# A change to a kernel

A Trainium2 kernel in raw Bass. Each change is traced through the code before it is run; then its result is given, and at the end why.

## The inputs

From the reference program:

~~~python
D_MODEL = 1024
BATCH = 1
SEQ = 1024
DEPTH = 2
N_MIXERS = 4
NORM_EPS = 1e-6
ROPE_THETA = 10000.0
LIN_CHUNK = 64
ATTN_BLOCK = 128
HGRN_EXPAND = 128
HGRN_HEADS = D_MODEL // HGRN_EXPAND
HGRN_DK = HGRN_EXPAND
HGRN_DV = D_MODEL // HGRN_HEADS
GLA_HEADS = 4
GLA_KEY_DIM = D_MODEL // 2
GLA_VALUE_DIM = D_MODEL
GLA_DK = GLA_KEY_DIM // GLA_HEADS
GLA_DV = GLA_VALUE_DIM // GLA_HEADS
GLA_GATE_RANK = 16
GLA_GATE_NORMALIZER = 16.0
RET_HEADS = 8
RET_DK = D_MODEL // RET_HEADS
RET_DV = 2 * D_MODEL // RET_HEADS
MLA_HEADS = 8
MLA_Q_LORA = 384
MLA_KV_LORA = 128
MLA_NOPE = 128
MLA_ROPE = 64
MLA_V = 128
MLA_QK = MLA_NOPE + MLA_ROPE
FFN_HIDDEN = -(-8 * D_MODEL // (3 * 256)) * 256
kernel_name = "hybrid_hgrn2_gla_retnet_mla_trunk"
~~~

The reference program's inputs, by name, type and shape:

~~~text
x: float32 [1, 1024, 1024]
positions: int32 [1, 1024]
norm_mix: float32 [2, 1024]
norm_ffn: float32 [2, 1024]
hgrn_w_in: float32 [1, 1024, 4096]
hgrn_g_norm: float32 [1, 128]
hgrn_w_out: float32 [1, 1024, 1024]
hgrn_lb_logits: float32 [3, 1024]
gla_w_in: float32 [1, 1024, 3088]
gla_w_gk_up: float32 [1, 16, 512]
gla_b_gk: float32 [1, 512]
gla_g_norm: float32 [1, 256]
gla_w_out: float32 [1, 1024, 1024]
ret_w_in: float32 [0, 1024, 6144]
ret_w_out: float32 [0, 2048, 1024]
mla_w_in: float32 [0, 1024, 576]
mla_g_q_lora: float32 [0, 384]
mla_g_kv_lora: float32 [0, 128]
mla_w_uq: float32 [0, 384, 1536]
mla_w_ukv: float32 [0, 128, 2048]
mla_g_qnorm: float32 [0, 192]
mla_g_knorm: float32 [0, 192]
mla_w_out: float32 [0, 1024, 1024]
ffn_w_gate_up: float32 [2, 1024, 5632]
ffn_w_down: float32 [2, 2816, 1024]
~~~

## The kernel

This version passes the check below. Parts that the changes do not touch are left out, as marked.

~~~python
from contextlib import ExitStack
import concourse.bass as bass
from concourse import mybir
ALU = mybir.AluOpType
ACT = mybir.ActivationFunctionType
F32 = mybir.dt.float32
F32R = mybir.dt.float32r
U8 = mybir.dt.uint8
P = 128
EPS = 1e-6
class Tile:
    def __init__(self, c, m=0, i=0):
        self.c, self.m, self.i = c, m, i
    def plus(self, k):
        return Tile(self.c + k, self.m, self.i)
    def count(self, k):
        return self.c + k + (self.i * self.m if self.m else 0)
    def slot(self):
        return self.c % 2
    def landed(self):
        return 16 * (self.c // 2 + 1) + (self.i * (8 * self.m) if self.m else 0)
# ... lines 22 to 28 stand in the diff
        self.rs = sem("xn_rs")
        self.dg = sem("xn_dg")
        self.bc = sem("xn_bc")
        self.ready = sem("xn_ready")
class MixerSignals:
    def __init__(self, sem, prefix):
# ... lines 35 to 42 left out
        self.level = sem(prefix + "level")
        self.decayed = sem(prefix + "decayed")
        self.merged = sem(prefix + "merged")
        self.vt = sem(prefix + "vt")
        self.vn = sem(prefix + "vn")
        self.kt_t = sem(prefix + "kt_t")
        self.kt_c = sem(prefix + "kt_c")
        self.u = sem(prefix + "u")
        self.states = sem(prefix + "states")
# ... lines 52 to 60 stand in the diff
        self.gs = sem(prefix + "gs")
        self.gated = sem(prefix + "gated")
        self.r_hi = sem(prefix + "r_hi")
        self.r_lo = sem(prefix + "r_lo")
class MlpSignals:
    def __init__(self, sem, prefix):
# ... lines 67 to 69 left out
        self.r_hi = sem(prefix + "r_hi")
        self.r_lo = sem(prefix + "r_lo")
def trunk(nc, x, norm_mix, norm_ffn, hgrn_w_in, hgrn_g_norm, hgrn_w_out, hgrn_lb_logits,
          gla_w_in, gla_w_gk_up, gla_b_gk, gla_g_norm, gla_w_out, ffn_w_gate_up, ffn_w_down, out):
    T, D = x.shape[1], x.shape[2]
    DT = D // P
    NC = T // P
    HALF = T // 2
    HH = D // P
    GH = 4
# ... lines 80 to 84 left out
    LEVELS = 7
# ... lines 86 to 89 left out
    with ctx:
# ... lines 91 to 93 left out
        at = [base]
        def place(name, shape, dt=F32, offset=None):
            nbytes = 1
            for s in shape[1:]:
                nbytes *= s
            nbytes *= 1 if dt == U8 else 4
            if offset is None:
                offset = at[0]
                at[0] += (nbytes + 31) // 32 * 32
            return nc.alloc_sbuf_tensor_at(name, shape, dt, offset=offset)
        xT = place("xT", [P, DT, T])
        h_hi = place("h_hi", [P, DT, T], F32R)
        h_lo = place("h_lo", [P, DT, T], F32R)
        w_raw = place("w_raw", [P, 2, 8, P])
        w_hi = place("w_hi", [P, 2, 8, P], F32R)
        w_lo = place("w_lo", [P, 2, 8, P], F32R)
# ... lines 110 to 123 stand in the diff
        r_hi = place("r_hi", [P, DT, T], F32R, s_at)
        ident = place("ident", [P, P])
        ones = place("ones", [P, P])
        cols = place("cols", [P, 64])
        mask = place("mask", [P, LEVELS, P // 2], U8)
# ... lines 129 to 134 stand in the diff
        rows = z[0:63, 0, 0:P]
        used = at[0] - base
        assert at[0] <= nc.sbuf_usable_end, (at[0], nc.sbuf_usable_end)
        arena = ctx.enter_context(nc.sbuf_tensor("arena", [P, used + 64], U8))
        MIX, FFN, LOGIT, HG, GG, BG = 0, 16, 32, 56, 57, 59
        pp = ctx.enter_context(nc.psum_tensor("pp", [P, 4, HALF], F32))
        pa = ctx.enter_context(nc.psum_tensor("pa", [P, 2, HALF], F32))
        pb = ctx.enter_context(nc.psum_tensor("pb", [P, 2, HALF], F32))
        def sem(name):
            return ctx.enter_context(nc.semaphore(name))
# ... lines 145 to 147 left out
        const, cols_t, cols_ready, lb_step, lb_exp, nb_ready, mask_step = (sem("const"), sem("cols_t"), sem("cols_ready"),
                                                                 sem("lb_step"), sem("lb_exp"), sem("nb_ready"), sem("mask_step"))
        x_turned, x_stored, x_sq = sem("x_turned"), sem("x_stored"), sem("x_sq")
        xn = NormSignals(sem)
        out_t, out_c, out_done = sem("out_t"), sem("out_c"), [sem("out_done0"), sem("out_done1")]
        mh, mg = MixerSignals(sem, "h_"), MixerSignals(sem, "g_")
        zf, zs, f_part = sem("zf"), sem("zs"), sem("f_part")
        ff = [MlpSignals(sem, f"ff{l}_") for l in range(2)]
        def halves(ap):
            return ap.rearrange("p (k t) -> p k t", k=2)
        def tok(ap):
            return ap.rearrange("p (c t) -> p c t", c=NC)
        def pair(t):
            return pp[:, 2 * t.slot():2 * t.slot() + 2, :]
        def rms2():
            return halves(rms_x[:, :])
# ... lines 164 to 170 stand in the diff
        vnH = vn[:, 0:NC * P].rearrange("p (c v) -> p c v", c=NC)
        vnG = vn[:, :].rearrange("p (c v) -> p c v", c=NC)
        ktc = tok(kt[:, :])
        def wcols(w, k0, n, col, width=P):
# ... lines 175 to 179 left out
        FFN_TILES = 2 * FT + 3 * DT
        N_GK = N_F0 + FFN_TILES
        N_G = N_GK + 1
# ... lines 183 to 251 left out
        def _(pe):
# ... lines 253 to 285 left out
            def level(m, h, j):
                b = 1 << j
                pe.wait_ge(m.decayed, h * STEPS + (1 + 2 * j))
                pe.wait_ge(m.merged, h * 8 + max(1, j))
                qv = qp[:, :].rearrange("p (c k s) -> p c k s", c=NC, s=2 * b)[:, :, :, b:]
                for c in range(NC):
                    mm = pe.matmul(pa[:, j % 2, c * 64:(c + 1) * 64].rearrange("p (k s) -> p k s", s=b),
                                   ks[:, c * P:(c + 1) * P], qv[:, c], start=True, stop=True)
                mm.then_inc(m.level, 1)
            def turn_keys(m, h):
                pe.wait_ge(m.decayed, h * STEPS + STEPS)
                for bank in (1, 0):
                    pe.wait_ge(m.merged, h * 8 + (7 if bank else 8))
                    if bank == 1 and m is mh:
                        pe.wait_ge(m.vn, h * 2 + 1)
                    if bank == 0 and m is mh:
                        pe.wait_ge(m.vn, h * 2 + 2)
                    for c in range(4 * bank, 4 * bank + 4):
                        mm = pe.transpose(pa[:, bank, (c % 4) * P:(c % 4 + 1) * P],
                                          ks[:, c * P:(c + 1) * P], ident[:, :])
                    mm.then_inc(m.kt_t, 1)
            def updates(h):
                pe.wait_ge(mh.kt_c, h * 2 + 2)
                for bank in (1, 0):
                    cs = range(4, 7) if bank else range(0, 4)
                    for c in cs:
                        mm = pe.matmul(pa[:, bank, (c % 4) * P:(c % 4 + 1) * P], ktc[:, c, :], vnH[:, c, :],
                                       start=True, stop=True)
                    mm.then_inc(mh.u, 1)
            def updates_g(h, part):
                pe.wait_ge(mg.kt_c, h * 2 + 2)
                for q in range(2):
                    if part:
                        pe.wait_ge(mg.states, h * 7 + 2 * (q + 1))
                    for c in (4 * part + 2 * q, 4 * part + 2 * q + 1):
                        if c < 7:
                            mm = pe.matmul(pa[:, 1 - q, (c % 2) * 256:(c % 2 + 1) * 256], ktc[:, c, :],
                                           vnG[:, c, :], start=True, stop=True)
                    mm.then_inc(mg.u, 1)
# ... lines 325 to 329 left out
            def inter(m, h, st):
                pe.wait_ge(m.states, h * 7 + 7)
                for c in range(1, NC):
# ... lines 333 to 347 stand in the diff
            pe.transpose(pp[:, 0, 0:63], rows, ident[0:63, 0:63]).then_inc(cols_t, 1)
            for c in range(NC):
                pe.wait_ge(x_in[c], 16)
                ps = pb if c % 2 else pa
                if c >= 2:
                    pe.wait_ge(x_stored, c - 1)
                for d in range(DT):
                    mm = pe.transpose(ps[:, d // 4, (d % 4) * P:(d % 4 + 1) * P], o[:, c, d * P:(d + 1) * P],
                                      ident[:, :])
                mm.then_inc(x_turned, 1)
            pe.wait_ge(cols_ready, 1)
            def h_ready(norm):
# ... lines 360 to 374 stand in the diff
                    pe.wait_ge(mh.merged, h * 8 + (7 if bank else 8))
                    if bank == 1:
                        pe.wait_ge(evac, zi_count(h))
                    for c in range(4 * bank, 4 * bank + 4):
                        mm = pe.transpose(pa[:, bank, (c % 4) * P:(c % 4 + 1) * P], z[:, 0, c * P:(c + 1) * P],
                                          ident[:, :])
                    mm.then_inc(mh.vt, 1)
            def zi_count(h):
                return 3 if isinstance(h, int) and h == 0 else h * 4 + 2
            def h_intra(h, later):
                if later:
                    pe.wait_ge(mh.onorm, h)
                else:
                    pe.wait_ge(xn.ready, 1)
# ... lines 389 to 399 stand in the diff
                    1: [lambda: level(mh, p, 6)], 3: [lambda: turn_values(p)],
                    5: [lambda: turn_keys(mh, p)], 7: [lambda: updates(p)]})
                tile(t.plus(1), h_hi, h_lo, slots={
                    1: [lambda: h_intra(p, later)], 3: [lambda: inter(mh, p, lambda c: stH[:, c, :])],
                    7: [lambda: h_stats(p)]})
                tile(t.plus(2), h_hi, h_lo, slots={
                    3: [lambda: h_spread(p), lambda: diagonal(mh, h)],
                    5: [lambda: level(mh, h, 0)], 7: [lambda: level(mh, h, 1)]})
# ... lines 408 to 416 stand in the diff
            for j in range(2, 6):
                level(mh, 0, j)
            hgrn(Tile(N_H + 3), 1, False)
            with pe.Fori(2, HH) as h:
# ... lines 421 to 443 stand in the diff
                    pe.wait_ge(evac, d_done + (N_END - DT))
                    if not first:
                        pe.wait_ge(out_c, d_done - 1)
                    for c in range(NC):
                        mm = pe.transpose(pa[:, c // 4, (c % 4) * P:(c % 4 + 1) * P],
                                          z[:, par, c * P:(c + 1) * P], ident[:, :])
                    mm.then_inc(out_t, 1)
                return emit
            def split_ready(m, order):
                def ready(k, at_k):
                    pe.wait_ge(m.r_lo, at_k + 1)
# ... lines 455 to 478 stand in the diff
                        pe.wait_ge(xn.ms, 3)
# ... lines 480 to 486 stand in the diff
                    mm.then_inc(zf, 1)
                return emit
            def g_turn_values(h, j):
                for bank in (0, 1):
                    if j == 0:
                        pe.wait_ge(evac, N_G + 1 if isinstance(h, int) and h == 0 else h * 6 + (N_G - 1))
                        if not (isinstance(h, int) and h == 0):
                            pe.wait_ge(mg.states, h * 7)
                            pe.wait_ge(mg.ms, h)
                    else:
                        pe.wait_ge(evac, N_G + 2 if isinstance(h, int) and h == 0 else h * 6 + N_G)
                        pe.wait_ge(mg.vn, h * 4 + bank + 1)
                    for c in range(4 * bank, 4 * bank + 4):
                        mm = pe.transpose(pa[:, bank, (c % 4) * P:(c % 4 + 1) * P], z[:, j, c * P:(c + 1) * P],
                                          ident[:, :])
                    mm.then_inc(mg.vt, 1)
# ... lines 503 to 505 left out
            def g_intra(h, j, later=True):
                if j == 0 and later:
                    pe.wait_ge(mg.onorm, h * 2)
                elif j == 0:
                    pe.wait_ge(zs, 5 * GH)
                if j == 1:
                    pe.wait_ge(mg.o_out, h * 2 + 1)
# ... lines 513 to 525 stand in the diff
                        {1: [lambda: level(mg, h, 3)], 3: [lambda: level(mg, h, 4)],
                         5: [lambda: level(mg, h, 5)], 7: [lambda: level(mg, h, 6)]})
            def gla(t, h, later):
# ... lines 529 to 548 stand in the diff
            for part in (a, b):
                for k in (1, 3, 5, 7):
                    for emit in part[k]:
                        emit()
            gla(Tile(N_G + 4), 1, False)
            with pe.Fori(2, GH) as h:
                gla(Tile(N_G - 2, 6, h), h, True)
# ... lines 556 to 568 stand in the diff
        def _(act):
            def split(t):
                act.wait_ge(landed[t.slot()], t.landed())
                if not (t.m == 0 and t.c < 2):
                    act.wait_ge(tile_done, t.count(-1))
                act.activation(w_hi[:, t.slot(), :, :], w_raw[:, t.slot(), :, :], ACT.Copy).then_inc(hi_ready, 1)
            def step(t):
                split(t.plus(2))
# ... lines 577 to 600 left out
            def keys_copy(m, h, first):
                if not first:
                    act.wait_ge(m.bc, h)
                for q, bank in enumerate((1, 0)):
                    act.wait_ge(m.kt_t, h * 2 + q + 1)
                    act.activation(kt[:, bank * HALF:(bank + 1) * HALF], pa[:, bank, :], ACT.Copy).then_inc(m.kt_c, 1)
            def values_copy(h, first):
                if not first:
                    act.wait_ge(mh.o_done, h)
                for q, bank in enumerate((1, 0)):
# ... lines 611 to 621 stand in the diff
            def sigmoid(t, slot, done):
                act.wait_ge(evac, t.count(1))
                act.activation(sg[:, :], z[:, slot, :], ACT.Sigmoid).then_inc(done, 1)
            def hgrn(t, h, first, gate=True):
# ... lines 626 to 630 left out
                if not first:
                    act.wait_ge(mh.q_ready, h)
# ... lines 633 to 639 stand in the diff
                step(t.plus(2))
                if not first:
# ... lines 642 to 648 left out
            last = HH - 1
            values_copy(last, False)
            keys_copy(mh, last, False)
# ... lines 652 to 658 stand in the diff
                        act.wait_ge(*w)
                    act.activation(r_hi[:, k, :], o[:, k, :], ACT.Copy).then_inc(m.r_hi, 1)
            def to_x(n0, norm=None, final=False, skip_last=False):
                def one(t, d):
                    step_t = not (final and t.m == 0 and t.c + 2 >= N_END)
                    if step_t:
                        step(t)
                    if norm is not None:
# ... lines 667 to 677 stand in the diff
                        if not (isinstance(d, int) and d < 2):
                            act.wait_ge(out_done[par], (d - par) * 8)
                        stage = (sg if par == 0 else aux)[:, :]
                        act.activation(halves(stage), pa[:, :, :], ACT.Copy).then_inc(out_c, 1)
                        act.wait_ge(out_c, d + 1)
                        dst = out[0].rearrange("(c p) d -> p c d", p=P)[:, :, bass.ds(d * P, P)]
# ... lines 684 to 700 left out
            def mlp(l, n0, norm):
                for f0, k, n, nd, end in ffn_starts(n0):
                    def pair_(t, i, f0=f0):
# ... lines 704 to 708 left out
                        dst = r_hi[:, i, :] if isinstance(i, int) else r_hi[:, bass.ds(i, 1), :].rearrange("p a t -> p (a t)")
# ... lines 710 to 714 left out
                    with act.Fori(lead, k) as i:
                        pair_(Tile(n, 2, i), i)
# ... lines 717 to 723 stand in the diff
                f = o[:, 4 + h, :]
                act.activation(halves(sg[:, :]), ps, ACT.Abs, bias=cols[:, BG + h:BG + h + 1]).then_inc(zs, 1)
                act.wait_ge(zs, 5 * h + 1)
                act.activation(sg[:, :], sg[:, :], ACT.Exp, scale=-1.0).then_inc(zs, 1)
                act.wait_ge(zs, 5 * h + 2)
                act.activation(sg[:, :], sg[:, :], ACT.Ln, bias=1.0).then_inc(zs, 1)
# ... lines 730 to 733 left out
                act.wait_ge(zs, 5 * h + 5)
                act.activation(sg[:, :], sg[:, :], ACT.Exp, scale=-1.0 / 16).then_inc(mg.sig_f, 1)
            store_rms(2)
            act.wait_ge(nb_ready, 1)
            step(Tile(N_GK))
            step(Tile(N_G))
# ... lines 740 to 747 stand in the diff
                for bank in (0, 1):
# ... lines 749 to 760 stand in the diff
                sigmoid(t, j, mg.sig_g)
            def gla(t, h):
# ... lines 763 to 779 left out
            with act.Fori(2, GH) as h:
                gla(Tile(N_G - 2, 6, h), h)
            keys_copy(mg, GH - 1, False)
            step(Tile(N_GO - 2))
            act.wait_ge(mg.gated, 2 * GH - 1)
            sigmoid(Tile(N_GO - 2), 0, mg.sig_g)
            g_out(GH - 1, 0)
            step(Tile(N_GO - 1))
            g_out(GH - 1, 1)
            split_out(mg, [0, 1, 2, 4, 5], {0: [(mg.gated, 2 * GH - 1)]})
            act.wait_ge(mg.gated, 2 * GH)
            sigmoid(Tile(N_GO - 1), 1, mg.sig_g)
            split_out(mg, [3, 6, 7], {3: [(mg.bc, GH)], 6: [(mg.gated, 2 * GH)], 7: [(mg.gated, 2 * GH + 1)]})
            to_x(N_GO, norm=3)
            mlp(1, N_F1, 3)
            for par in range(2):
                act.wait_ge(out_done[par], 16 * DT // 2)
        @block.vector
# ... lines 798 to 804 stand in the diff
            dve.wait_ge(lb_step, 1)
            dve.tensor_tensor(lbt[:, 4, :], lbt[:, 3, :], lg[:, 2], ALU.max).then_inc(lb_step, 1)
            dve.wait_ge(lb_step, 2)
            dve.tensor_tensor(lbt[:, 0:3, :], lg, lbt[:, 4:5, :].to_broadcast([P, 3, HH]),
                              ALU.subtract).then_inc(lb_step, 1)
# ... lines 810 to 816 left out
            dve.tensor_tensor(lbt[:, 4, :], lbt[:, 0, :], lbt[:, 3, :], ALU.mult).then_inc(lb_step, 1)
            dve.wait_ge(lb_step, 7)
            dve.tensor_scalar(lbt[:, 5, :], lbt[:, 4, :], -1.0, 1.0, ALU.mult, ALU.add).then_inc(lb_step, 1)
            dve.tensor_scalar(nbg[:, :], cols[:, BG:BG + GH], -1.0, None, ALU.mult).then_inc(nb_ready, 1)
            for c in range(NC):
                dve.wait_ge(x_turned, c + 1)
# ... lines 823 to 835 stand in the diff
                                         dyn(h_hi, d).bitcast(F32), ALU.mult, ALU.subtract).then_inc(xn.lo, 1)
# ... lines 837 to 842 stand in the diff
                dve.tensor_tensor(halves(dst), pair(t), rms2(), ALU.mult).then_inc(evac, 1)
            def gate_of(m, h):
                return fg[:, 0:T] if m is mh else dyn(o, h + 4)
            def decay0(m, h):
                dve.wait_ge(m.diag, h + 1)
                dve.tensor_tensor(qp[:, :], qp[:, :], gate_of(m, h), ALU.mult).then_inc(m.decayed, 1)
# ... lines 849 to 866 left out
            def merge(m, h, j):
                b = 1 << j
                dst = sc[:, :, :].rearrange("p c (k s) -> p c k s", s=2 * b)[:, :, :, b:]
                src = pa[:, j % 2, :].rearrange("p (c k s) -> p c k s", c=NC, s=b)
# ... lines 871 to 875 left out
            def states(m, h, st, width):
# ... lines 877 to 879 left out
                for c in range(7):
# ... lines 881 to 886 left out
                    src = pa[:, bank, (c % per) * width:(c % per + 1) * width]
# ... lines 888 to 893 left out
            def mean_sq(m, h, count, dv):
                dve.wait_ge(m.stats, count)
                dve.tensor_scalar(ms[:, :], pa[:, 1, 0:NC], 1.0 / dv, EPS, ALU.mult, ALU.add).then_inc(m.ms, 1)
# ... lines 897 to 900 left out
            def hgrn(t, h, first):
# ... lines 902 to 918 left out
                if not first:
                    mean_sq(mh, p, h, P)
                dve.wait_ge(mh.sig_q, h + 1)
# ... lines 922 to 928 stand in the diff
                merge_diag(mh, h, first)
                level_done(mh, h, 0)
# ... lines 931 to 940 left out
            last = HH - 1
# ... lines 942 to 945 left out
            def split_out(m, order, first):
                for at_k, k in enumerate(order):
                    dve.wait_ge(m.r_hi, first + at_k + 1)
                    dve.tensor_tensor(r_lo[:, k, :], o[:, k, :], r_hi[:, k, :].bitcast(F32),
                                      ALU.subtract).then_inc(m.r_lo, 1)
# ... lines 951 to 964 stand in the diff
                    dve.wait_ge(tile_done, t.count(1))
                    xs = dyn(xT, d)
                    if final:
                        par = t.slot() ^ (n0 % 2)
                        if not (isinstance(d, int) and d < 2):
                            dve.wait_ge(out_t, d - 1)
                        dve.tensor_tensor(halves(z[:, par, :]), halves(xs), pair(t), ALU.add).then_inc(evac, 1)
                    else:
                        dve.tensor_tensor(halves(xs), halves(xs), pair(t), ALU.add).then_inc(evac, 1)
# ... lines 974 to 979 stand in the diff
                    one(Tile(n0, 2, i), i * 2)
                    one(Tile(n0 + 1, 2, i), i * 2 + 1)
# ... lines 982 to 1019 left out
            queries(Tile(N_G + 2), 0)
            keys(Tile(N_G + 3))
# ... lines 1022 to 1035 stand in the diff
                keys(t.plus(3))
                g_levels(t, h, False)
                dve.wait_ge(mg.vt, h * 4 + 4)
# ... lines 1039 to 1042 left out
                level_done(mg, h, 6)
            with dve.Fori(1, GH) as h:
                gla(Tile(N_G - 2, 6, h), h)
# ... lines 1046 to 1056 stand in the diff
            mlp(1, N_F1, 3)
        @block.gpsimd
        def _(pool):
            def dyn(ten, k):
                return ten[:, k, :] if isinstance(k, int) else ten[:, bass.ds(k, 1), :].rearrange("p a t -> p (a t)")
            pool.memset(ones[:, :], 1.0).then_inc(const, 1)
            pool.wait_ge(const, 1)
# ... lines 1064 to 1069 stand in the diff
                src = ones[:, 0:64].rearrange("p (k s) -> p k s", s=b)
                pool.affine_select(m0, src, [[-2 * b, 64 // b], [0, b]], ALU.is_ge, 0.0, base=0,
# ... lines 1072 to 1083 left out
            def step(t):
                split(t.plus(2))
# ... lines 1086 to 1092 left out
            def block_gates(m, h):
                for j in range(7):
                    if j:
                        pool.wait_ge(m.blocks, h * 7 + j)
                    src = (fg[:, 0:T] if m is mh else dyn(o, h + 4)) if j == 0 else fg[:, goff(j):goff(j) + (T >> j)]
                    src = src.rearrange("p (k two) -> p k two", two=2)
                    pool.tensor_tensor(fg[:, goff(j + 1):goff(j + 1) + (T >> (j + 1))].unsqueeze(2),
                                       src[:, :, 0:1], src[:, :, 1:2], ALU.mult).then_inc(m.blocks, 1)
# ... lines 1101 to 1123 left out
            def to_x(n0, final=False):
                pairs = DT // 2 - (1 if final else 0)
                with pool.Fori(0, pairs) as i:
                    step(Tile(n0, 2, i))
                    step(Tile(n0 + 1, 2, i))
# ... lines 1129 to 1146 left out
            def gla_forget(h):
                pool.wait_ge(mg.sig_f, h + 1)
                pool.tensor_tensor(o[:, 4 + h, :], o[:, 4 + h, :], sg[:, :], ALU.mult).then_inc(f_part, 1)
            step(Tile(N_GK))
# ... lines 1151 to 1163 stand in the diff
                power(mg.ms, h, mg.rs)
                step(t.plus(2))
# ... lines 1166 to 1199 left out
~~~

## The check

Each version is built for the chip and then run in the instruction-level simulator with its race detector on. The run must end, and the outputs must be finite and agree with the reference within bounds. A version can fail by a data race, a semaphore race, a deadlock, NaN or inf, wrong values, a read of memory that it has not written, or a refusal by the build. The simulator fills memory that was never written with NaN and refuses most reads of bytes that still belong to an earlier tile. The race detector takes semaphore waits and drains, with what follows from them, as order. Queue order serves between TensorE's matmuls and transposes, except in the row-tile case below; on another engine it does not order a compute instruction's write after an earlier compute instruction's read, whatever the distance. It also counts as data races, when nothing orders them, two engines on one PSUM bank and 32-partition quadrant, reads included; two matmuls from different row tiles of one tiling mode into one bank and quadrant; and two Pool instructions in which different Q7 cores both read or both write the same 16 partitions, the cores being counted from each operand's start partition. A wait on an engine's compute instruction covers its earlier compute instructions. Most reads of SBUF or PSUM bytes last written under another tensor's name are refused, padding included.

## Change 1, to the kernel above

~~~diff
--- before.py
+++ after.py
@@ -22,7 +22,9 @@
 class NormSignals:
     def __init__(self, sem):
         self.sq = sem("xn_sq")
+        self.sum = sem("xn_sum")
         self.stats = sem("xn_stats")
+        self.parts = sem("xn_parts")
         self.hi = sem("xn_hi")
         self.lo = sem("xn_lo")
         self.ms = sem("xn_ms")
@@ -52,9 +54,11 @@
         self.o_done = sem(prefix + "o_done")
         self.o_sq = sem(prefix + "o_sq")
         self.o_out = sem(prefix + "o_out")
+        self.sq_sum = sem(prefix + "sq_sum")
         self.stats = sem(prefix + "stats")
         self.ms = sem(prefix + "ms")
         self.rs = sem(prefix + "rs")
+        self.parts = sem(prefix + "parts")
         self.dg = sem(prefix + "dg")
         self.bc = sem(prefix + "bc")
         self.onorm = sem(prefix + "onorm")
@@ -110,14 +114,18 @@
         rms_x = place("rms_x", [P, T])
         z = place("z", [P, 2, T])
         sg = place("sg", [P, T])
+        aux_at = at[0]
         aux = place("aux", [P, T])
+        dg_lo = place("dg_lo", [P, T], F32R, aux_at)
         o_at = at[0]
         o = place("o", [P, DT, T])
         s_at = at[0]
         qp = place("qp", [P, T])
         ks = place("ks", [P, T])
         sc = place("sc", [P, NC, P])
+        kt_at = at[0]
         kt = place("kt", [P, T])
+        dg_hi = place("dg_hi", [P, T], F32R, kt_at)
         fg = place("fg", [P, 2 * T])
         vn = place("vn", [P, 2 * T])
         r_lo = place("r_lo", [P, DT, T], F32R, o_at)
@@ -129,6 +137,9 @@
         mhalf = place("mhalf", [P, NC])
         ms = place("ms", [P, NC])
         rs = place("rs", [P, NC])
+        rs_hi = place("rs_hi", [P, NC], F32R)
+        rs_lo = place("rs_lo", [P, NC])
+        ones_r = place("ones_r", [P, P], F32R)
         ssq = place("ssq", [P, NC])
         lbt = place("lbt", [P, 6, HH])
         nbg = place("nbg", [P, GH])
@@ -164,7 +175,6 @@
         def goff(j):
             return 2 * T - ((2 * T) >> j)
         sq = kt[:, :]
-        dg = kt[:, :]
         g128 = fg[:, goff(7):goff(7) + NC]
         stH = fg[:, 0:7 * P].rearrange("p (c v) -> p c v", c=7)
         stG = fg[:, 0:7 * 2 * P].rearrange("p (c v) -> p c v", c=7)
@@ -333,15 +343,16 @@
                     mm = pe.matmul(pb[:, c // 4, (c % 4) * P:(c % 4 + 1) * P], st(c - 1), qp[:, c * P:(c + 1) * P],
                                    start=False, stop=True, skip_group_check=True)
                 mm.then_inc(m.o_done, 1)
-            def stats_of(ps, src, start, done):
+            def stats_of(ps, src, done):
                 for c in range(NC):
                     mm = pe.matmul(ps[:, c:c + 1], src[:, c * P:(c + 1) * P], ones[:, 0:1],
-                                   start=(start and c == 0), stop=True, skip_group_check=True)
+                                   start=True, stop=True)
                 mm.then_inc(done, 1)
-            def spread(src, done):
+            def spread(done):
                 for half in range(2):
-                    mm = pe.matmul(pb[:, half, :], ones[:, :], src[:, half * HALF:(half + 1) * HALF],
-                                   start=True, stop=True)
+                    for src in (dg_hi, dg_lo):
+                        mm = pe.matmul(pb[:, half, :], ones_r[:, :], src[:, half * HALF:(half + 1) * HALF],
+                                       start=(src is dg_hi), stop=(src is dg_lo))
                 mm.then_inc(done, 1)
             pe.wait_ge(const, 2)
             pe.wait_ge(rows_in, 96)
@@ -360,15 +371,15 @@
                 def ready(k, at_k):
                     pe.wait_ge(xn.lo, DT * norm + k + 1)
                 return ready
-            def x_stats(d_count, start):
+            def x_stats(norm):
                 def emit():
-                    pe.wait_ge(xn.sq, d_count)
-                    stats_of(pa[:, 1, :], aux[:, :], start, xn.stats)
+                    pe.wait_ge(xn.sum, 7 * norm)
+                    stats_of(pa[:, 1, :], aux[:, :], xn.stats)
                 return emit
             def x_spread(norm):
                 def emit():
-                    pe.wait_ge(xn.dg, norm + 1)
-                    spread(aux[:, :], xn.bc)
+                    pe.wait_ge(xn.dg, 2 * norm + 2)
+                    spread(xn.bc)
                 return emit
             def turn_values(h):
                 for bank in (1, 0):
@@ -389,11 +400,11 @@
                 intra(mh, h, lambda c: vnH[:, c, :])
             def h_stats(h):
                 pe.wait_ge(mh.o_sq, h + 1)
-                stats_of(pa[:, 1, :], sq, True, mh.stats)
+                stats_of(pa[:, 1, :], sq, mh.stats)
             def h_spread(h):
-                pe.wait_ge(mh.dg, h + 1)
+                pe.wait_ge(mh.dg, h * 2 + 2)
                 pe.wait_ge(mh.o_out, h + 1)
-                spread(dg, mh.bc)
+                spread(mh.bc)
             def hgrn(t, h, later):
                 p = h - 1
                 tile(t, h_hi, h_lo, slots={
@@ -408,9 +419,8 @@
                 tile(t.plus(3), h_hi, h_lo, slots={
                     1: [lambda: level(mh, h, 2)], 3: [lambda: level(mh, h, 3)],
                     5: [lambda: level(mh, h, 4)], 7: [lambda: level(mh, h, 5)]})
-            x_spread(0)()
             hgrn_first = Tile(N_H)
-            tile(hgrn_first, h_hi, h_lo, ready=h_ready(0))
+            tile(hgrn_first, h_hi, h_lo, ready=h_ready(0), slots={7: [x_spread(0)]})
             tile(hgrn_first.plus(1), h_hi, h_lo)
             tile(hgrn_first.plus(2), h_hi, h_lo, slots={3: [lambda: diagonal(mh, 0)],
                                                         5: [lambda: level(mh, 0, 0)], 7: [lambda: level(mh, 0, 1)]})
@@ -421,23 +431,17 @@
                 hgrn(Tile(N_H - 1, 4, h), h, True)
             last = HH - 1
             tile(Tile(N_HO - 1), h_hi, h_lo, slots={
-                1: [lambda: level(mh, last, 6)], 3: [lambda: turn_values(last)],
-                5: [lambda: turn_keys(mh, last)], 7: [lambda: updates(last)]})
-            h_intra(last, True)
+                0: [lambda: level(mh, last, 6)], 2: [lambda: turn_values(last)],
+                3: [lambda: turn_keys(mh, last)], 4: [lambda: updates(last)], 6: [lambda: h_intra(last, True)]})
             inter(mh, last, lambda c: stH[:, c, :])
-            def to_x(n0, n, ready, order=None, first_slots=None, norm=None, final=False):
-                def slot(d_done, start, par):
-                    if norm is not None:
-                        return {3: [x_stats(d_done, start)]}
-                    if final:
-                        return {3: [turn_out(d_done, par)]}
-                    return {}
-                base_d = DT * (norm - 1) if norm is not None else 0
+            def to_x(n0, n, ready, order=None, first_slots=None, final=False):
+                def slot(d_done, par):
+                    return {3: [turn_out(d_done, par)]} if final else {}
                 tile(Tile(n0), r_hi, r_lo, n, slots=first_slots, ready=ready, order=order)
-                tile(Tile(n0 + 1), r_hi, r_lo, n, slots=slot(base_d + 1, True, 0))
+                tile(Tile(n0 + 1), r_hi, r_lo, n, slots=slot(1, 0))
                 with pe.Fori(1, DT // 2) as i:
-                    tile(Tile(n0, 2, i), r_hi, r_lo, n, slots=slot(i * 2 + base_d, False, 1))
-                    tile(Tile(n0 + 1, 2, i), r_hi, r_lo, n, slots=slot(i * 2 + (base_d + 1), False, 0))
+                    tile(Tile(n0, 2, i), r_hi, r_lo, n, slots=slot(i * 2, 1))
+                    tile(Tile(n0 + 1, 2, i), r_hi, r_lo, n, slots=slot(i * 2 + 1, 0))
             def turn_out(d_done, par):
                 def emit():
                     first = isinstance(d_done, int) and d_done == 1
@@ -455,24 +459,24 @@
                 return ready
             order_h = [0, 1, 2, 4, 5, 6, 3, 7]
             to_x(N_HO, 8, split_ready(mh, order_h), order_h,
-                 {1: [lambda: h_stats(last)], 5: [lambda: h_spread(last)]}, norm=1)
+                 {1: [lambda: h_stats(last)], 5: [lambda: h_spread(last)]})
             def mlp(l, n0, norm):
                 for f0, k, n, nd, end in ffn_starts(n0):
                     lead = 1 if f0 == 0 else 0
                     if lead:
                         tile(Tile(n), h_hi, h_lo, ready=h_ready(norm),
-                             slots={1: [x_stats(DT * norm, False)], 5: [x_spread(norm)]})
+                             slots={2: [x_stats(norm)], 7: [x_spread(norm)]})
                         tile(Tile(n + 1), h_hi, h_lo)
                     with pe.Fori(lead, k) as i:
                         tile(Tile(n, 2, i), h_hi, h_lo)
                         tile(Tile(n + 1, 2, i), h_hi, h_lo)
                     def hid_ready(kk, at_k, f0=f0):
                         pe.wait_ge(ff[l].r_lo, f0 + kk + 1)
-                    to_x(nd, k, hid_ready, norm=norm + 1 if end and l == 0 else None, final=end and l == 1)
+                    to_x(nd, k, hid_ready, final=end and l == 1)
             mlp(0, N_F0, 1)
             def z_gate(h):
                 def emit():
-                    ps = pb if h % 2 else pa
+                    ps = pb if h else pa
                     if h == 0:
                         pe.wait_ge(up_in, 16)
                         pe.wait_ge(evac, N_GK + 1)
@@ -480,7 +484,7 @@
                     if h == 1:
                         pe.wait_ge(xn.ready, 3)
                     if h >= 2:
-                        pe.wait_ge(zs, 5 * (h - 1))
+                        pe.wait_ge(zs, 5 * h)
                     for half in range(2):
                         mm = pe.matmul(ps[:, half, :], o[0:RANK, 0, h * P:(h + 1) * P],
                                        aux[0:RANK, half * HALF:(half + 1) * HALF], start=True, stop=True)
@@ -513,13 +517,13 @@
                 intra(mg, h, lambda c: vnG[:, c, j * P:(j + 1) * P])
             def g_inter(h, j):
                 inter(mg, h, lambda c: stG[:, c, j * P:(j + 1) * P])
-            def g_stats(h, j):
-                pe.wait_ge(mg.o_sq, h * 2 + j + 1)
-                stats_of(pa[:, 1, :], sq, j == 0, mg.stats)
+            def g_stats(h):
+                pe.wait_ge(mg.sq_sum, h + 1)
+                stats_of(pa[:, 1, :], sq, mg.stats)
             def g_spread(h):
-                pe.wait_ge(mg.dg, h + 1)
+                pe.wait_ge(mg.dg, h * 2 + 2)
                 pe.wait_ge(mg.o_out, h * 2 + 2)
-                spread(dg, mg.bc)
+                spread(mg.bc)
             def g_levels(h):
                 return ({1: [lambda: g_diag(h)], 3: [lambda: level(mg, h, 0)],
                          5: [lambda: level(mg, h, 1)], 7: [lambda: level(mg, h, 2)]},
@@ -529,20 +533,20 @@
                 p = h - 1
                 tile(t, h_hi, h_lo, slots={1: [lambda: turn_keys(mg, p)], 3: [lambda: updates_g(p, 0)],
                                            5: [lambda: updates_g(p, 1)], 7: [lambda: g_intra(p, 0, later)]})
-                tile(t.plus(1), h_hi, h_lo, slots={1: [lambda: g_inter(p, 0)], 5: [lambda: g_stats(p, 0)],
-                                                   7: [lambda: g_intra(p, 1), lambda: g_inter(p, 1)]})
-                tile(t.plus(2), h_hi, h_lo, slots={3: [lambda: g_stats(p, 1)], 7: [lambda: g_turn_values(h, 0)]})
+                tile(t.plus(1), h_hi, h_lo, slots={1: [lambda: g_inter(p, 0)],
+                                                   5: [lambda: g_intra(p, 1), lambda: g_inter(p, 1)]})
+                tile(t.plus(2), h_hi, h_lo, slots={1: [lambda: g_stats(p)], 7: [lambda: g_turn_values(h, 0)]})
                 tile(t.plus(3), h_hi, h_lo, slots={1: [lambda: g_spread(p)], 3: [lambda: g_turn_values(h, 1)]})
                 a, b = g_levels(h)
                 tile(t.plus(4), h_hi, h_lo, slots=a)
                 tile(t.plus(5), h_hi, h_lo, slots=b)
-            tile(Tile(N_GK), h_hi, h_lo, ready=h_ready(2), slots={1: [x_stats(DT * 2, False)], 5: [x_spread(2)]})
+            tile(Tile(N_GK), h_hi, h_lo, ready=h_ready(2), slots={2: [x_stats(2)], 7: [x_spread(2)]})
             tile(Tile(N_G), h_hi, h_lo, slots={3: [z_gate(0)], 7: [z_gate(1)]})
             tile(Tile(N_G + 1), h_hi, h_lo, slots={7: [z_gate(2)]})
             tile(Tile(N_G + 2), h_hi, h_lo, slots={7: [z_gate(3)]})
             def first_values(j):
                 if j == 0:
-                    pe.wait_ge(zs, 15)
+                    pe.wait_ge(zs, 5)
                 g_turn_values(0, j)
             tile(Tile(N_G + 3), h_hi, h_lo, slots={5: [lambda: first_values(0)], 7: [lambda: first_values(1)]})
             a, b = g_levels(0)
@@ -556,13 +560,12 @@
             lastg = GH - 1
             tile(Tile(N_GO - 2), h_hi, h_lo, slots={
                 1: [lambda: turn_keys(mg, lastg)], 3: [lambda: updates_g(lastg, 0)],
-                5: [lambda: updates_g(lastg, 1)], 7: [lambda: g_intra(lastg, 0)]})
+                4: [lambda: updates_g(lastg, 1)], 6: [lambda: g_intra(lastg, 0)], 7: [lambda: g_inter(lastg, 0)]})
             tile(Tile(N_GO - 1), h_hi, h_lo, slots={
-                1: [lambda: g_inter(lastg, 0)], 5: [lambda: g_stats(lastg, 0)],
-                7: [lambda: g_intra(lastg, 1), lambda: g_inter(lastg, 1)]})
+                2: [lambda: g_intra(lastg, 1), lambda: g_inter(lastg, 1)], 6: [lambda: g_stats(lastg)]})
             order_g = [0, 1, 2, 4, 5, 3, 6, 7]
             to_x(N_GO, 8, split_ready(mg, order_g), order_g,
-                 {1: [lambda: g_stats(lastg, 1)], 4: [lambda: g_spread(lastg)]}, norm=3)
+                 {1: [lambda: g_spread(lastg)]})
             mlp(1, N_F1, 3)
             turn_out(DT, 1)()
         @block.scalar
@@ -611,11 +614,9 @@
                     act.wait_ge(mh.vt, h * 2 + q + 1)
                     act.activation(vnH[:, 4 * bank:4 * bank + 4, :],
                                    pa[:, bank, :].rearrange("p (c v) -> p c v", c=4), ACT.Copy).then_inc(mh.vn, 1)
-            def out_copy(m, n_done, o_tile, col, sq_wait=None):
+            def out_copy(m, n_done, o_tile, col, sq_to):
                 act.wait_ge(m.o_done, n_done)
-                if sq_wait:
-                    act.wait_ge(*sq_wait)
-                act.activation(halves(sq), pb[:, :, :], ACT.Square).then_inc(m.o_sq, 1)
+                act.activation(halves(sq_to), pb[:, :, :], ACT.Square).then_inc(m.o_sq, 1)
                 act.activation(halves(o_tile), pb[:, :, :], ACT.Copy, scale=col).then_inc(m.o_out, 1)
             def o_tile(k):
                 return o[:, bass.ds(k, 1), :].rearrange("p a t -> p (a t)") if not isinstance(k, int) else o[:, k, :]
@@ -633,7 +634,7 @@
                     act.wait_ge(mh.gated, h)
                 sigmoid(t, 0, mh.sig_f)
                 if not first:
-                    out_copy(mh, h, o_tile(p), cols[:, HG:HG + 1])
+                    out_copy(mh, h, o_tile(p), cols[:, HG:HG + 1], sq)
                 step(t.plus(1))
                 act.wait_ge(mh.f_ready, h + 1)
                 sigmoid(t.plus(1), 1, mh.sig_q)
@@ -652,7 +653,7 @@
             step(Tile(N_HO - 1))
             act.wait_ge(mh.gated, HH)
             sigmoid(Tile(N_HO - 1), 1, mh.sig_g)
-            out_copy(mh, HH, o[:, last, :], cols[:, HG:HG + 1])
+            out_copy(mh, HH, o[:, last, :], cols[:, HG:HG + 1], sq)
             def split_out(m, order, waits):
                 for k in order:
                     for w in waits.get(k, ()):
@@ -667,11 +668,12 @@
                         gains = MIX + DT if norm == 2 else FFN + DT * (norm // 2)
                         xs = xT[:, d, :] if isinstance(d, int) else xT[:, bass.ds(d, 1), :].rearrange("p a t -> p (a t)")
                         hi = h_hi[:, d, :] if isinstance(d, int) else h_hi[:, bass.ds(d, 1), :].rearrange("p a t -> p (a t)")
-                        if not (isinstance(d, int) and d == 0):
-                            act.wait_ge(xn.stats, d + DT * (norm - 1))
+                        if not (isinstance(d, int) and d < 2):
+                            act.wait_ge(xn.sum, d + (7 * (norm - 1) - 1))
                         act.wait_ge(evac, t.count(1))
                         act.activation(hi, xs, ACT.Copy, scale=cols[:, bass.ds(d + gains, 1)]).then_inc(xn.hi, 1)
-                        act.activation(aux[:, :], xs, ACT.Square).then_inc(xn.sq, 1)
+                        sq_to = aux if isinstance(d, int) and d == 0 else sg
+                        act.activation(sq_to[:, :], xs, ACT.Square).then_inc(xn.sq, 1)
                     if final:
                         par = t.slot() ^ (n0 % 2)
                         act.wait_ge(out_t, d + 1)
@@ -717,7 +719,7 @@
                     to_x(nd, norm=norm + 1 if end and l == 0 else None, final=end and l == 1)
             mlp(0, N_F0, 1)
             def gate_parts(h):
-                ps = (pb if h % 2 else pa)[:, :, :]
+                ps = (pb if h else pa)[:, :, :]
                 act.wait_ge(zf, h + 1)
                 if h:
                     act.wait_ge(f_part, h)
@@ -740,8 +742,9 @@
             gate_parts(0)
             step(Tile(N_G + 1))
             gate_parts(1)
+            step(Tile(N_G + 2))
             gate_parts(2)
-            step(Tile(N_G + 2))
+            step(Tile(N_G + 3))
             gate_parts(3)
             act.wait_ge(f_part, GH)
             def g_values_copy(h, j):
@@ -749,12 +752,11 @@
                     act.wait_ge(mg.vt, h * 4 + 2 * j + bank + 1)
                     act.activation(vnG[:, 4 * bank:4 * bank + 4, j * P:(j + 1) * P],
                                    pa[:, bank, :].rearrange("p (c v) -> p c v", c=4), ACT.Copy).then_inc(mg.vn, 1)
-            step(Tile(N_G + 3))
             g_values_copy(0, 0)
             g_values_copy(0, 1)
             def g_out(h, j):
                 out_copy(mg, h * 2 + j + 1, o_tile(h * 2 + j), cols[:, GG + j:GG + j + 1],
-                         (mg.stats, h * 2 + 1) if j else None)
+                         aux[:, :] if j else sq)
             def g_gate(t, p, j):
                 if j:
                     act.wait_ge(mg.gated, p * 2 + 2)
@@ -798,7 +800,7 @@
         def _(dve):
             def dyn(ten, k):
                 return ten[:, k, :] if isinstance(k, int) else ten[:, bass.ds(k, 1), :].rearrange("p a t -> p (a t)")
-            dve.wait_ge(const, 3 + LEVELS)
+            dve.wait_ge(const, 4 + LEVELS)
             dve.wait_ge(cols_ready, 1)
             lg = cols[:, LOGIT:LOGIT + 3 * HH].rearrange("p (l h) -> p l h", l=3)
             dve.tensor_tensor(lbt[:, 3, :], lg[:, 0], lg[:, 1], ALU.max).then_inc(lb_step, 1)
@@ -823,13 +825,16 @@
                 ps = pb if c % 2 else pa
                 dve.tensor_copy(xT[:, :, c * P:(c + 1) * P],
                                 ps[:, :, :].rearrange("p k (d t) -> p (k d) t", d=4)).then_inc(x_stored, 1)
-            def diag_of(m_rs, count, dst, done):
-                dve.wait_ge(m_rs, count)
-                dve.tensor_tensor(tok(dst), ident[:, :].unsqueeze(1).to_broadcast([P, NC, P]),
-                                  rs[:, :].unsqueeze(2).to_broadcast([P, NC, P]), ALU.mult).then_inc(done, 1)
-            dve.wait_ge(x_sq, NC)
-            dve.tensor_scalar(ms[:, :], ssq[:, :], 1.0 / D, EPS, ALU.mult, ALU.add).then_inc(xn.ms, 1)
-            diag_of(xn.rs, 1, aux[:, :], xn.dg)
+            def diag_of(m, n):
+                dve.wait_ge(m.rs, n + 1)
+                dve.tensor_copy(rs_hi[:, :], rs[:, :]).then_inc(m.parts, 1)
+                dve.wait_ge(m.parts, n * 2 + 1)
+                dve.tensor_tensor(rs_lo[:, :], rs[:, :], rs_hi[:, :].bitcast(F32), ALU.subtract).then_inc(m.parts, 1)
+                for part, dst in ((rs_hi[:, :].bitcast(F32), dg_hi), (rs_lo[:, :], dg_lo)):
+                    if dst is dg_lo:
+                        dve.wait_ge(m.parts, n * 2 + 2)
+                    dve.tensor_tensor(tok(dst[:, :]), ident[:, :].unsqueeze(1).to_broadcast([P, NC, P]),
+                                      part.unsqueeze(2).to_broadcast([P, NC, P]), ALU.mult).then_inc(m.dg, 1)
             def h_lo_of(d, gains, count):
                 dve.wait_ge(xn.hi, count)
                 dve.scalar_tensor_tensor(dyn(h_lo, d), dyn(xT, d), cols[:, bass.ds(d + gains, 1)],
@@ -837,6 +842,9 @@
             dve.wait_ge(x_stored, NC)
             for d in range(DT):
                 h_lo_of(d, MIX, d + 1)
+            dve.wait_ge(x_sq, NC)
+            dve.tensor_scalar(ms[:, :], ssq[:, :], 1.0 / D, EPS, ALU.mult, ALU.add).then_inc(xn.ms, 1)
+            diag_of(xn, 0)
             dve.wait_ge(xn.ready, 1)
             def scaled(t, dst):
                 dve.wait_ge(tile_done, t.count(1))
@@ -922,7 +930,7 @@
                 dve.scalar_tensor_tensor(qp[:, :], z[:, 1, :], SCALE, sg[:, :], ALU.mult,
                                          ALU.mult).then_inc(mh.q_ready, 1)
                 if not first:
-                    diag_of(mh.rs, h, dg, mh.dg)
+                    diag_of(mh, p)
                     o_norm(mh, p, (p,))
                 dve.wait_ge(mh.q_ready, h + 1)
                 decay0(mh, h)
@@ -951,14 +959,14 @@
             split_out(mh, [0, 1, 2], 0)
             mean_sq(mh, last, HH, P)
             split_out(mh, [4, 5], 3)
-            diag_of(mh.rs, HH, dg, mh.dg)
+            diag_of(mh, HH - 1)
             split_out(mh, [6], 5)
             o_norm(mh, last, (last,))
             split_out(mh, [3, 7], 6)
             def x_factor(norm):
-                dve.wait_ge(xn.stats, DT * norm)
+                dve.wait_ge(xn.stats, norm)
                 dve.tensor_scalar(ms[:, :], pa[:, 1, 0:NC], 1.0 / D, EPS, ALU.mult, ALU.add).then_inc(xn.ms, 1)
-                diag_of(xn.rs, norm + 1, aux[:, :], xn.dg)
+                diag_of(xn, norm)
                 dve.wait_ge(xn.ready, norm + 1)
             def to_x(n0, norm=None, final=False):
                 def one(t, d):
@@ -974,6 +982,9 @@
                     if norm is not None:
                         gains = MIX + DT if norm == 2 else FFN + DT * (norm // 2)
                         h_lo_of(d, gains, d + (DT * norm + 1))
+                        if not (isinstance(d, int) and d == 0):
+                            dve.wait_ge(xn.sq, d + (DT * (norm - 1) + 1))
+                            dve.tensor_tensor(aux[:, :], aux[:, :], sg[:, :], ALU.add).then_inc(xn.sum, 1)
                 one(Tile(n0), 0)
                 one(Tile(n0 + 1), 1)
                 with dve.Fori(1, DT // 2) as i:
@@ -1022,14 +1033,18 @@
             g_levels(Tile(N_G), 0, True)
             for j in range(2, 7):
                 level_done(mg, 0, j)
+            def squares(h):
+                dve.wait_ge(mg.o_sq, h * 2 + 2)
+                dve.tensor_tensor(sq, sq, aux[:, :], ALU.add).then_inc(mg.sq_sum, 1)
             def gla(t, h):
                 p = h - 1
                 states(mg, p, stG, 2 * P)
                 dve.wait_ge(mg.gated, h * 2 - 1)
                 scaled(t, z[:, 0, :])
                 scaled(t.plus(1), z[:, 1, :])
-                mean_sq(mg, p, h * 2, 2 * P)
-                diag_of(mg.rs, h, dg, mg.dg)
+                squares(p)
+                mean_sq(mg, p, h, 2 * P)
+                diag_of(mg, p)
                 dve.wait_ge(mg.o_done, h * 2)
                 queries(t.plus(2), h)
                 o_norm(mg, p, (h * 2 - 2, h * 2 - 1))
@@ -1046,11 +1061,12 @@
             states(mg, GH - 1, stG, 2 * P)
             dve.wait_ge(mg.gated, 2 * GH - 1)
             scaled(Tile(N_GO - 2), z[:, 0, :])
+            squares(GH - 1)
             scaled(Tile(N_GO - 1), z[:, 1, :])
             split_out(mg, [0, 1, 2], 0)
-            mean_sq(mg, GH - 1, 2 * GH, 2 * P)
+            mean_sq(mg, GH - 1, GH, 2 * P)
             split_out(mg, [4, 5], 3)
-            diag_of(mg.rs, GH, dg, mg.dg)
+            diag_of(mg, GH - 1)
             o_norm(mg, GH - 1, (2 * GH - 2, 2 * GH - 1))
             split_out(mg, [3, 6, 7], 5)
             to_x(N_GO, norm=3)
@@ -1064,6 +1080,7 @@
             pool.affine_select(ident[:, :], ones[:, :], [[-1, P]], ALU.is_equal, 0.0, base=0,
                                channel_multiplier=1).then_inc(const, 1)
             pool.memset(mhalf[:, :], -0.5).then_inc(const, 1)
+            pool.tensor_copy(ones_r[:, :], ones[:, :]).then_inc(const, 1)
             for j in range(LEVELS):
                 b = 1 << j
                 m0 = qp[:, 64 * j:64 * j + 64].rearrange("p (k s) -> p k s", s=b)
@@ -1151,13 +1168,13 @@
             step(Tile(N_G))
             gla_forget(0)
             step(Tile(N_G + 1))
+            pool.wait_ge(f_part, 1)
+            block_gates(mg, 0)
             gla_forget(1)
+            step(Tile(N_G + 2))
             gla_forget(2)
-            step(Tile(N_G + 2))
+            step(Tile(N_G + 3))
             gla_forget(3)
-            step(Tile(N_G + 3))
-            pool.wait_ge(f_part, GH)
-            block_gates(mg, 0)
             def gla(t, h):
                 step(t)
                 step(t.plus(1))
~~~

### Trace

1. The hunks, in diff order.
- New semaphores `xn_sum`, `xn_parts`, `sq_sum` and `parts`.
- `dg_lo` (F32R) aliases `aux`; `dg_hi` (F32R) aliases `kt`; new tiles `rs_hi`, `rs_lo`, `ones_r`; the name `dg` goes.
- `stats_of` uses start=True on every column. `spread` becomes two F32R matmuls per half, into `pb`.
- `x_stats` runs once per norm and waits on `xn.sum`. `x_spread` and `h_spread` wait on doubled `dg` counts. `x_spread(0)` moves to slot 7 of the first tile.
- The last HGRN tile uses slots 0, 2, 3, 4, 6.
- `z_gate` puts heads 1 to 3 in `pb` and waits `5 * h`.
- `g_stats` runs once per head, on `sq_sum`. The tail tiles get new slots, with `g_stats(lastg)` at slot 6 of tile N_GO-1.
- ScalarE: `out_copy` takes a target, to_x squares go to `aux` or `sg`, and steps are reordered among `gate_parts`.
- VectorE: new `diag_of`, sums into `aux`, and `squares`. GpSimd: the `ones_r` copy and reordered gates.

2. New constants. Pool increments `const` for ones, ident, mhalf and now `ones_r`, so VectorE's `4 + LEVELS` matches the extra increment. PE's `const, 2` still means ident. PE first reads `ones_r` after `xn.dg` 2, which VectorE posts after its `const` wait.

3. `diag_of`. For n=0 `parts` goes to 1 (rs_hi), then 2 (rs_lo), and each is awaited before its readers. Can rs_hi be overwritten at n+1 while the earlier diagonal still reads it? The next `mean_sq` or `x_factor` posts `ms` after that diagonal on VectorE, Pool's power follows `ms`, and `dve.wait_ge(m.rs, n + 1)` follows Pool. That chain covers the old reads.

4. `spread`. dg_hi opens the group in each bank and dg_lo closes it, one group per bank, so no other group's bits are cleared. `stats_of` clears the bank's bits on each column, but nothing accumulates there. The Trainium skill's PSUM page says that start clears bits and leaves data, so the earlier columns survive.

5. Square sums in to_x, norm 1. At d=0 ScalarE fills `aux`; at d=1 it fills `sg`. VectorE waits `xn.sq` 2, adds, and `xn.sum` becomes 1. At d=2 ScalarE waits 2+0-1=1 before rewriting `sg`. At d=7 it waits 6, and the final sum is 7. `x_stats(1)` waits 7. For norm 2, d=2 waits 2+7-1=8=7+1. The counts agree, and VectorE's next add follows `xn.sq`, which is itself behind the previous sum.

6. What does a step on ScalarE wait for? `split(t)` waits `tile_done >= t.count(-1)` and `step(t)` is `split(t.plus(2))`, so step(c) waits for c+1. VectorE's `scaled` waits `tile_done, t.count(1)`, also c+1, for the results of tile c. So step(c) waits until tile c has finished all its matmuls, as it must to reuse that weight slot.

7. Is a slot emitted before or after the last matmul of a tile? The body of `tile` is left out. The kernel before the change has `first_values(1)` in slot 7 of tile N_G+3, waiting `mg.vn` 1, which ScalarE posts in `g_values_copy(0, 0)` after `step(Tile(N_G + 3))`. That kernel runs to the end, so slot 7 lies behind the matmul that posts tile_done. Slot 6 lies ahead of the k=7 matmuls.

8. z_gate. Gate parts 1 follow `step(Tile(N_G + 1))`, and `z_gate(2)` in slot 7 of that tile waits zs 10. By step 7 the tile's increment precedes slot 7, so ScalarE's step passes, gate_parts(1) brings zs to 10 and z_gate(2) proceeds. `z_gate(3)` waits 15 in slot 7 of N_G+2, and gate_parts(2) delivers it by the same path. No cycle. Rewriting `pb` after zs 10 or 15 follows the Abs and Relu reads of it.

9. HGRN tail, tile N_HO-1. The slot 2 and 3 transposes feed `values_copy(last)` and `keys_copy(last)`, both printed ahead of `step(Tile(N_HO - 1))`. `updates` at slot 4 waits kt_c from those copies. `h_intra(last)` at slot 6 waits onorm 7, from the previous head. None needs ScalarE work behind that step.

10. GLA loop. `g_stats(p)` is in slot 1 of t+2 and needs both squares. `g_inter(p, 1)` ends in slot 5 of t+1. VectorE reaches `squares(p)` after `scaled(t.plus(1))`, satisfied once t+1 finishes. ScalarE's order in `gla` is left out, but the old `g_stats(p, 1)` in slot 3 of t+2 already needed `g_out(p, 1)`, so the dependence is not new there. `g_turn_values(h, 0)` waits `mg.ms, h`, which protects the statistics in `pa` bank 1.

11. GLA tail, GH=4, lastg=3. PE's tile N_GO-1 is `2: [g_intra(lastg, 1), g_inter(lastg, 1)], 6: [g_stats(lastg)]`. `g_stats(3)` waits `mg.sq_sum` 4. Its only producer is `squares(3)`, which waits `mg.o_sq` 8. The eighth o_sq is the Square inside `g_out(3, 1)`. ScalarE's unchanged order is `g_out(GH - 1, 0)`, `step(Tile(N_GO - 1))`, `g_out(GH - 1, 1)`.

12. What does that step need? It is split(N_GO+1), with m=0 and c>=2, so it waits `tile_done >= N_GO`, meaning tile N_GO-1 is complete. That tile's k=7 matmuls stand behind slot 6 in PE's queue. The ring is: PE at sq_sum 4, VectorE at o_sq 8, ScalarE at tile_done N_GO, PE. No other printed increment of these semaphores breaks it.

13. Did the old form avoid this? Its tile N_GO-1 waited only for o_sq 7 (slot 5) and o_out 7 (slot 7), both from `g_out(3, 0)`, ahead of the step. The second statistics came in slot 1 of tile N_GO, after the step could pass. Moving the full-head statistics into slot 6 created the new dependence.

14. Weighing. The constants, diagonal parts, square sums and gate reordering hold on the printed lines. The ring in steps 11 and 12 does not depend on timing, and no printed line gives an earlier race. The forecast is that execution stops at the end of the GLA mixer with PE, ScalarE and VectorE waiting on each other. The remaining doubt is the unprinted body of `tile`.

Verdict before the run: it deadlocks (chance of passing: 4 in 100).

### Result

The version deadlocked.

~~~text
DeadlockException: Deadlock detected!
simulate(): machine quiescent with 63 timeline(s) still parked — deadlock:
  core 0 I-455: parked on SemWait { wait: SyncWait { sync_type: semaphore, id: 103, ant_name: Some("lo_ready"), wait_mode: sem_ge_reg, wait_value: None, wait_reg: Some("SP_tmp_452") }, receive_overhead_ns: 0 }
  core 0 I-4768: parked on SemWait { wait: SyncWait { sync_type: semaphore, id: 194, ant_name: Some("g_sq_sum"), wait_mode: sem_ge_imm, wait_value: Some(4), wait_reg: None }, receive_overhead_ns: 29 }
  core 0 I-6916: parked on SemWait { wait: SyncWait { sync_type: semaphore, id: 104, ant_name: Some("tile_done"), wait_mode: sem_ge_imm, wait_value: Some(133), wait_reg: None }, receive_overhead_ns: 8 }
[cut]
~~~

## Trying a fix

Steps 11 and 12 found this ring. I-4768, parked on `g_sq_sum` 4, is PE's `g_stats(3)`; I-6916, on `tile_done` 133, fits ScalarE's `step(Tile(N_GO - 1))`. The `lo_ready` line is likely a follower; the rest is cut. Squaring before that step keeps the early statistics.

~~~diff
--- before.py
+++ after.py
@@ -787,6 +787,6 @@
             sigmoid(Tile(N_GO - 2), 0, mg.sig_g)
             g_out(GH - 1, 0)
+            g_out(GH - 1, 1)
             step(Tile(N_GO - 1))
-            g_out(GH - 1, 1)
             split_out(mg, [0, 1, 2, 4, 5], {0: [(mg.gated, 2 * GH - 1)]})
             act.wait_ge(mg.gated, 2 * GH)
~~~

`g_out(3, 1)` needs `o_done` 8, posted in slot 2 of tile N_GO-1, whose `o_out` 7 comes from `g_out(3, 0)`. ScalarE can then post `o_sq` 8, VectorE `sq_sum` 4, and PE finishes the tile. No count or space changes. `g_spread` in slot 1 of N_GO needs Pool's left-out power, which likely precedes its next step. A race in the second MLP could still be hidden, but that risk is modest. Chance of passing: 85 in 100.

The patched version passed the check.

The pass confirms that the ring is gone and that the left-out Pool order and the second MLP, both named as risks, do not fail the check; the patched version was not run on a chip. The patch cures the fault and keeps `g_stats(lastg)` in slot 6. It gives up ScalarE's splitting of tile N_GO+1's weights ahead of that Square and Copy. Moving `g_stats(lastg)` to slot 1 of tile N_GO, before `g_spread(lastg)`, is another place, untested.

## Why change 1 failed

The deciding rule comes from the code: each queue stops at its unmet wait, so work printed behind that wait cannot supply what another engine needs to reach it. Before the change, the second half's statistics stood in tile N_GO, beyond the tile for which ScalarE's step waits. A chip would hang too, since the Trainium skill's hang page names unsatisfiable semaphore waits as a usual cause; not run.

The trace in hindsight. The forecast was right. Steps 11 and 12 decided it, and their counts hold.

Step 13 is false in "waited only for o_sq 7 (slot 5) and o_out 7 (slot 7)". The old tile also waited, through `g_inter`, for `mg.states` 3 * 7 + 7 = 28, in slots 1 and 7. VectorE posts that, so the conclusion stands.

Step 7 inferred the slot order from the passing kernel, because the body of `tile` is left out; steps 8 and 12 rest on it. The deadlock supports slot 6 standing before the tile's end. The patched version, identical to the failing one but for the moved line, settles that the gate reordering and HGRN tail of steps 8 and 9 do not block. Step 10 left ScalarE's order in `gla` unread, and that pass settles that the loop does not block either.

To carry over. When a wait is moved earlier in a queue, follow its producer back through every engine and check that no queue on the way first waits for work that stands behind the moved wait, such as the end of the same tile. Check the loop body and the unrolled tail separately, since their issue orders can differ.
